# A change to a kernel

A Trainium2 kernel in raw Bass. Each change is traced through the code before it is run; then its result is given, and at the end why.

## The inputs

From the reference program:

~~~python
D_MODEL = 1024
BATCH = 1
SEQ = 512
DEPTH = 1
DN_HEADS = 8
DN_HEAD_DIM = 128
DN_DIM = DN_HEADS * DN_HEAD_DIM
DN_CHUNK = 64
CONV_WIDTH = 4
SGU_GROUPS = 8
SGU_GROUP_DIM = 128
SGU_DIM = SGU_GROUPS * SGU_GROUP_DIM
SGU_CHUNK = 128
N_GROUPS = 4
EXPERTS_PER_GROUP = 4
N_EXPERTS = N_GROUPS * EXPERTS_PER_GROUP
TOP_K_IN_GROUP = 2
EXPERT_FF = 256
DEEPNORM_ALPHA = (2.0 * DEPTH) ** 0.25
DEEPNORM_BETA = (8.0 * DEPTH) ** -0.25
LN_EPS = 1e-5
NORM_EPS = 1e-6
PROJ_SIZES = (3 * DN_DIM, DN_DIM, DN_HEADS, DN_HEADS, 2 * SGU_DIM, D_MODEL, D_MODEL)
PROJ_DIM = sum(PROJ_SIZES)
DEPTH_2 = 2
N_MIXERS = 2
BLOCK_Q = 128
EPS = 1e-6
FOX_HEADS = 16
FOX_HEAD_DIM = D_MODEL // FOX_HEADS
FOX_IN = 3 * D_MODEL + FOX_HEADS
FORGET_BIAS_INIT = 3.0
MLA_HEADS = 16
MLA_Q_RANK = 384
MLA_KV_RANK = 256
MLA_NOPE_DIM = 64
MLA_ROPE_DIM = 32
MLA_V_DIM = 64
MLA_QK_DIM = MLA_NOPE_DIM + MLA_ROPE_DIM
MLA_IN = MLA_Q_RANK + MLA_KV_RANK + MLA_ROPE_DIM
ROPE_THETA = 10000.0
D_EXPERT = 256
def setup_inputs(seed=0):
    out = dict(first_inputs(seed))
    for name, value in second_inputs(seed + 1).items():
        if name != "x":
            out[name + "_2"] = value
    return out
def setup_inputs(seed=0):
    import zlib
    import numpy as np
    out = dict(_drawn_inputs(seed))
    spreads = {}
    factors = {'sgu_ln_g': 3.916,
     'sgu_ln_b': 8.0,
     'router_group_b': 8.0,
     'router_expert_b': 8.0,
     'b_ada_2': 3.686,
     'mix_norm_2': 8.0,
     'ffn_norm_2': 3.396,
     'fox_q_norm_2': 8.0,
     'fox_k_norm_2': 8.0,
     'mla_q_lat_norm_2': 8.0,
     'mla_kv_lat_norm_2': 8.0,
     'mla_q_norm_2': 8.0,
     'mla_k_norm_2': 8.0,
     'moe_b_grp_2': 7.414,
     'moe_b_rt_2': 8.0}
    for name, (base, spread) in spreads.items():
        noise = np.random.default_rng([zlib.crc32(name.encode()), seed]).standard_normal(out[name].shape)
        drawn = base * np.exp(spread * noise) if base else spread * noise
        out[name] = __import__('jax').numpy.asarray(drawn.astype(out[name].dtype))
    for name, factor in factors.items():
        out[name] = (out[name] * factor).astype(out[name].dtype)
    return out
~~~

## The kernel

This version passes the check below. Parts that the changes do not touch are left out, as marked.

~~~python
from collections import namedtuple
from contextlib import ExitStack
import concourse.bass as bass
from concourse import mybir
ALU = mybir.AluOpType
ACT = mybir.ActivationFunctionType
F32 = mybir.dt.float32
I32 = mybir.dt.int32
X_AXIS = mybir.AxisListType.X
P = 128
BANK = 512
N_BANKS = 8
# ... lines 13 to 16 left out
        self.sem, self.made, self.at, self.due = sem, 0, 0, 0
# ... lines 18 to 25 left out
    def value(self, name, i=0):
        return i * len(self.names) + (self.base + self.names.index(name) + 1)
    def done(self, ins, name):
        assert self.names[self.at % len(self.names)] == name, (name, self.names[self.at % len(self.names)])
        self.at += 1
        ins.then_inc(self.sem, 1)
    def wait(self, eng, name, i=0):
        eng.wait_ge(self.sem, self.value(name, i))
Rows = namedtuple("Rows", "nth index late w1 w2 mod_loads y_in early")
class Weights:
    def __init__(self, ring, landed):
        self.ring, self.landed = ring, landed
        self.chunks, self.slots, self.ready, self.used = [], [], [], {}
# ... lines 39 to 51 stand in the diff
    def take(self, n):
        first = self.taken
        self.taken += n
        return range(first, first + n)
    def slot(self, chunk):
        return self.ring[self.slots[chunk]]
    def wait_landed(self, eng, chunk):
        eng.wait_ge(self.landed[self.slots[chunk]], self.ready[chunk])
    def mark_used(self, chunk, sem, value):
        self.used[chunk] = (sem, value)
# ... lines 62 to 64 left out
    def issue(self, sp, most=None):
        most = len(self.chunks) if most is None else most
        end = self.issued + most
        while self.issued < end and self.issued < len(self.chunks) and self.chunks[self.issued] is not None:
            old = self.before(self.issued)
            if old is not None:
# ... lines 71 to 78 stand in the diff
    T = S // P
    KD = DM // P
    H = D["a_log"].shape[1]
    CONV = D["conv_w"].shape[1]
    DN = H * D["dn_norm_g"].shape[1]
# ... lines 84 to 86 left out
    NG = D["router_group_w"].shape[2]
# ... lines 88 to 94 left out
    with ctx:
        def sb(name, shape, dt=F32):
            return ctx.enter_context(nc.sbuf_tensor(name, shape, dt))
        def sem(name):
            return ctx.enter_context(nc.semaphore(name))
        bank = [ctx.enter_context(nc.psum_tensor(f"bank{i}", [P, BANK], F32)) for i in range(N_BANKS)]
        ident = sb("ident", [P, P])
# ... lines 102 to 123 left out
        PE, AC, DV, PO = (Steps(sem(n)) for n in ("pe_steps", "act_steps", "dve_steps", "pool_steps"))
        loaded = sem("loaded")
        loads = [0]
        W = Weights(ring, [sem(f"slot{i}_landed") for i in range(RING)])
        def load(eng, dst, src):
            eng.dma_start(dst, src).then_inc(loaded, 16)
# ... lines 130 to 132 left out
        def rows(w):
            return w.rearrange("(k p) n -> p k n", p=P)
        def plan_cols(w, lo, hi, step=BANK, slots=None):
            k = w.shape[0] // P
            for c in range(lo, hi, step):
                n = min(step, hi - c)
                W.plan([(lambda s, k=k, n=n: s[:, 0:k * n].rearrange("p (k n) -> p k n", k=k), rows(w)[:, :, c:c + n])],
                       slots[(c - lo) // step] if slots else None)
# ... lines 141 to 144 left out
        def plan_experts(gate, up, down):
            for e in range(NE):
                gu = [(lambda s, i=i: s[:, :].rearrange("p (g k n) -> p g k n", g=2, k=KD)[:, i, :, :], rows8(w[e]))
                      for i, w in enumerate((gate, up))]
                dn = [(lambda s: s[:, 0:KF * DM].rearrange("p (k n) -> p k n", k=KF), rows(down[e]))]
# ... lines 150 to 156 stand in the diff
        plan_cols(w_in, 3 * DN, 4 * DN)
        plan_cols(w_in, GD_OFF, GD_OFF + DM)
        plan_cols(D["w_dn_out"][0], 0, DM)
# ... lines 160 to 230 left out
        def span(t, half=BANK):
# ... lines 232 to 241 left out
        NL = 7
# ... lines 243 to 315 left out
        with nc.Block() as block:
            @block.tensor
            def _(pe):
                def turn(b):
# ... lines 320 to 322 left out
                    for t in range(T):
                        last = nc.tensor.transpose(bank[4 + b % 4][:, t * P:(t + 1) * P], conv_out[b % 2][:, t * P:(t + 1) * P], ident[:, :])
# ... lines 325 to 331 stand in the diff
                    w = W.slot(chunk)[:, :].rearrange("p (k n) -> p k n", k=KD)
                    for k in range(KD):
# ... lines 334 to 336 left out
                    if b % 4 == 3:
                        W.mark_used(chunk, PE.sem, PE.value(("block", b)))
# ... lines 339 to 347 left out
            def _(dve):
                for b in range(NB):
                    acc, src = conv_acc[b % 2], bank[b % 4]
# ... lines 351 to 360 left out
            def _(act):
                for b in range(NB):
# ... lines 363 to 367 left out
                    dst = (q_tok, k_tok, vd_tok)[b // 8][:, :, (b % 8) * P:(b % 8 + 1) * P]
# ... lines 369 to 387 left out
            def _(sp):
                sp.dma_start(ab_w, rows(w_in)[:, :, 4 * DN:UV_OFF]).then_inc(ab_landed, 16)
# ... lines 390 to 416 left out
        with nc.Block() as block:
            @block.tensor
            def _(pe):
                for j, (n, t) in enumerate(jobs):
# ... lines 421 to 433 left out
                    if t == T - 1:
                        W.mark_used(ids[n], PE.sem, PE.value(("sum", n, t)))
            @block.vector
            def _(dve):
# ... lines 438 to 453 left out
                DV.done(nc.vector.tensor_scalar(tmp_a, a_in, -1.0, None, ALU.mult), "neg")
                DV.wait(dve, "neg")
# ... lines 456 to 528 left out
        with nc.Block() as block:
            @block.tensor
            def _(pe):
# ... lines 532 to 535 left out
                for j, (n, t) in enumerate(gate_jobs):
# ... lines 537 to 544 left out
                    if t == T - 1:
                        W.mark_used(ids[n], PE.sem, PE.value(("sum", n, t)))
# ... lines 547 to 568 left out
                def out_job(j):
# ... lines 570 to 581 left out
                    if t == T - 1:
                        W.mark_used(out_ids[n], PE.sem, PE.value(("out", n, t)))
# ... lines 584 to 655 left out
        HH = H // 2
        heads = lambda a: a.rearrange("p (h n) -> p h n", h=H)
        qT = heads(buf[3][:, 0:DM])
        kT, decT = heads(buf[3][:, 2048:3072]), heads(buf[3][:, 3072:4096])
        qk, negT, inv_t, inv = (heads(buf[5][:, i * DM:(i + 1) * DM]) for i in range(4))
        lev, r_rows, kd, vnew = (heads(buf[4][:, i * DM:(i + 1) * DM]) for i in range(4))
        gcol, gtot = sc[:, 448:456], sc[:, 456:464]
        e_g, e_tot, e_rest, g_key = (sc[:, 464 + 8 * i:472 + 8 * i] for i in range(4))
        st_h = heads(state[:, :])
        LV = range(1, NL)
        halves = range(2)
        HU = 2
        units = range(H // HU)
        z_id = W.take(1)[0]
        L_WIDE = 5
        narrow = [x for l in range(1, L_WIDE + 1) for u in units
                  for x in [("lev", l, u)] + ([("dinv", l, u - 1)] if u else [("dinv", l - 1, units[-1])] if l > 1 else [])] + [("dinv", L_WIDE, units[-1])]
        products = (narrow + [("turn", L_WIDE, u) for u in units] +
                    [(s, l, u) for l in range(L_WIDE + 1, NL) for s in ("lev", "dinv") for u in units])
# ... lines 675 to 684 stand in the diff
        for steps in (PE, DV):
            steps.without(len(halves))
        state_zeroed = sem("state_zeroed")
        UNIT_BANK = (2, 3, 4, 0)
        Z_AT = (2, 6, 7)
        QS_BANK, O_BANK, S_BANK, Z_BANK = (5, 6), (0, 1), (5, 6), 7
        b4 = lambda i: bank[i][:, :].rearrange("p (h n) -> p h n", h=HH)
        hs = lambda h: slice(HH * h, HH * h + HH)
        per_head = lambda a, n=H: bcast(a.unsqueeze(2), P, n, P)
        with nc.Block() as block:
            @block.tensor
            def _(pe):
# ... lines 697 to 701 left out
                for c in range(T):
# ... lines 703 to 717 left out
                    for h in range(H):
                        last = nc.tensor.transpose(bank[5 + h // HH][:, (h % HH) * P:(h % HH + 1) * P], heads(k_tok[:, c, :])[:, h, :], ident[:, :])
                    PE.done(last, "kT")
                    if not c:
# ... lines 722 to 728 stand in the diff
                            last = nc.tensor.matmul(bank[UNIT_BANK[u]][:, j * P:(j + 1) * P], kT[:, h, :], kT[:, h, :], start=True, stop=True)
                        PE.done(last, ("kk", u))
                    for h in halves:
# ... lines 732 to 739 left out
                    def level_product(l, u):
                        if l - 1 == L_WIDE:
                            AC.wait(pe, ("turn", l - 1, u), c)
                        else:
                            DV.wait(pe, ("turn", l - 1, u) if l > 1 else ("t0", u), c)
# ... lines 745 to 756 left out
                    for u in units:
                        DV.wait(pe, ("add", L_WIDE, u), c)
# ... lines 759 to 765 left out
                    DV.wait(pe, ("add", NL - 1, units[-1]), c)
# ... lines 767 to 794 left out
            def _(act):
                nc.scalar.preload_act_table_set("natural_log_exp_and_others")
                for c in range(T):
                    PE.wait(act, "qT", c)
# ... lines 799 to 801 left out
                    AC.done(nc.scalar.activation(sc[:, 448:464], bank[2][:, 0:2 * H], ACT.Copy), "g")
                    AC.wait(act, "g", c)
# ... lines 804 to 809 stand in the diff
                    us = lambda u: slice(HU * u, HU * u + HU)
                    for l in LV:
# ... lines 812 to 824 left out
            def _(dve):
                for c in range(T):
# ... lines 827 to 829 left out
                    DV.done(nc.vector.tensor_tensor(g_key, gcol, be_c, ALU.subtract), "g_key")
                    DV.wait(dve, "g_key", c)
                    DV.done(nc.vector.tensor_tensor(e_rest, gtot, g_key, ALU.subtract), "rest")
                    for h in halves:
# ... lines 834 to 842 stand in the diff
                        PE.wait(dve, ("kk", u), c)
                        DV.done(nc.vector.scalar_tensor_tensor(out=negT[:, two, :], in0=bank[UNIT_BANK[u]][:, 0:HU * P].rearrange("p (h n) -> p h n", h=HU),
                                                               scalar=-1.0, in1=decT[:, two, :], op0=ALU.mult, op1=ALU.mult), ("neg", u))
                        DV.wait(dve, ("neg", u), c)
                        PO.wait(dve, "eye", c)
                        DV.done(nc.vector.copy_predicated(inv_t[:, two, :], bcast(level_mask[:, 0, :].bitcast(I32).unsqueeze(1), P, HU, P),
# ... lines 849 to 858 stand in the diff
                                inv_t[:, HU * u:HU * u + HU, :], bcast(level_mask[:, l, :].bitcast(I32).unsqueeze(1), P, HU, P),
                                bank[UNIT_BANK[u]][:, 0:HU * P].rearrange("p (h n) -> p h n", h=HU)), ("add", l, u))
# ... lines 861 to 884 left out
            def _(pool):
                nc.gpsimd.memset(state[:, :], 0.0).then_inc(state_zeroed, 1)
                for c in range(T):
# ... lines 888 to 893 left out
                    AC.wait(pool, "rest", c)
                    PO.done(nc.gpsimd.tensor_tensor(kd, k_c, per_head(e_rest), ALU.mult), "kd")
                    DV.wait(pool, ("qk", 1), c)
# ... lines 897 to 899 left out
            def _(sp):
                W.mark_used(z_id, PE.sem, PE.value("z", T - 1))
# ... lines 902 to 917 left out
        pe_n, ac_n = [], [("square", t) for t in range(T)] + ["log", "inv"] + [("z", t) for t in range(T)]
        for j in range(len(zg_jobs)):
            pe_n += (turned(j - TURN_AT) if 0 <= j - TURN_AT < T else []) + sums(j, j + 1)
            ac_n += ([("kept", j - TURN_AT)] if 0 <= j - TURN_AT < T else []) + [drained(j)]
        dv_n = [("ssq", t) for t in range(T)] + ["eps"] + [("unit", t) for t in range(T)] + [("z", 0, t) for t in range(T)]
        dv_n += [("z", 1, 0), ("z", 1, 1), ("kept", 0), ("z", 1, 2), ("kept", 1), ("z", 1, 3), ("kept", 2), ("kept", 3)]
        stage(pe_n, ac_n, dv_n, [("gain", t) for t in range(T)])
        with nc.Block() as block:
            @block.tensor
            def _(pe):
                def job(j):
# ... lines 929 to 937 left out
                    if t == T - 1:
                        W.mark_used(ids[n], PE.sem, PE.value(("sum", n, t)))
# ... lines 940 to 1020 left out
        pe_n = [("sum",) + j for j in dn_jobs[:6]] + turned(0) + [("sum",) + dn_jobs[6]] + turned(1) + [("sum",) + dn_jobs[7]] + turned(2) + turned(3)
        dv_n = []
# ... lines 1023 to 1026 left out
        with nc.Block() as block:
            @block.tensor
            def _(pe):
                def job(j):
# ... lines 1031 to 1037 left out
                    if t == T - 1:
                        W.mark_used(ids[n], PE.sem, PE.value(("sum", n, t)))
# ... lines 1040 to 1093 left out
        E_in, E_pe, E_act, E_dve, E_out, E_is, E_row = (sem("extra_" + n) for n in ("landed", "pe", "act", "dve", "stored", "slots", "row"))
# ... lines 1095 to 1119 left out
        def moe(outT, gain, shift, gate_w, up_w, down_w, group_w, group_b, expert_w, expert_b, x_tok, y_in, early, late=None, mod=None):
# ... lines 1121 to 1123 left out
            NGR = NG + 1
# ... lines 1125 to 1128 left out
            slot_is, gt, ge, rk, first, second = f(0, 2 * T * P), f(0, 320), f(320, 320), f(640, 80), f(720, 80), f(800, 80)
# ... lines 1130 to 1161 left out
            L_PARTS = ((0, 2), (2, 3), (3, 4))
# ... lines 1163 to 1178 left out
            with nc.Block() as block:
# ... lines 1180 to 1594 left out
                def _(act):
# ... lines 1596 to 1613 left out
                    def load_down(e, par):
                        act.dma_start(w_dn[par], dr[:, bass.ds(e, 1), :, :].rearrange("p e k n -> p (e k) n")).then_inc(W.landed[2 + par], 16)
# ... lines 1616 to 1758 left out
        class Combine:
# ... lines 1760 to 1785 left out
            def all_stored(self, eng):
                for stored in y_stored:
                    eng.wait_ge(stored, 16 * NE // 2 * (self.rows.nth + 1))
            def gather(self, pool):
                self.all_stored(pool)
                for t in range(T):
                    rest = t in self.rows.early
                    for i in range(2):
                        at = self.rows.late if rest else self.rows.index
                        nc.gpsimd.indirect_dma_start(
                            out=self.rows.y_in[2 * t + i], out_offset=None, in_=y_rows[:, :],
                            in_offset=bass.IndirectOffsetOnAxis(ap=at[:, i * T + t:i * T + t + 1], axis=0),
                            bounds_check=ROWS - 1 if rest else None, oob_is_err=not rest).then_inc(gathered[2 * t + i], 16)
# ... lines 1799 to 1801 left out
            def sums(self, pe):
# ... lines 1803 to 1805 left out
                pe.wait_ge(loaded, self.rows.mod_loads)
# ... lines 1807 to 1873 left out
            def add(self, dve, t, of=(0, 1)):
# ... lines 1875 to 1877 left out
                for i in of:
                    w = (self.rows.w1, self.rows.w2)[i]
                    if i:
                        dve.wait_ge(DV.sem, DV.value(("add", t, 0)))
                    dve.wait_ge(gathered[2 * t + i], self.landed[2 * t + i])
                    DV.done(nc.vector.scalar_tensor_tensor(out=x, in0=self.rows.y_in[2 * t + i], scalar=w[:, t:t + 1], in1=x, op0=ALU.mult, op1=ALU.add), ("add", t, i))
            def statistics(self, dve, t):
                dve.wait_ge(DV.sem, DV.value(("add", t, 1)))
                for h in range(2):
                    DV.done(nc.vector.bn_stats(self.stats[t][:, 6 * h:6 * h + 6], resid[:, t, span(h)]), ("half", t, h))
                dve.wait_ge(DV.sem, DV.value(("half", t, 1)))
# ... lines 1889 to 1897 left out
        NHB = D["fox_b_f_2"].shape[1]
# ... lines 1899 to 1902 left out
        TURNED_HEADS = 3
        def attention(dk, q, k, v, turned_at, out_at, q_root, k_gain):
# ... lines 1905 to 1908 left out
            o_pair = T4(scr[:, 6 * BANK:7 * BANK], P)
            turned = [[work[0:dk, turned_at + (2 * i + m) * S:turned_at + (2 * i + m + 1) * S] for m in range(2)] for i in range(TURNED_HEADS)]
            outT = work[:, out_at:out_at + KD * S].rearrange("p (k s) -> p k s", k=KD)
            mx, inv = small[:, 64:128], small[:, 128:192]
            hd = range(NHB)
            units = [(h, t) for h in hd for t in range(T)]
            N = len(units)
            N_S = 3
            TURN_LAG, PV_LAG = 3, 4
            AHEAD = TURN_LAG - 1
            q_at = {T * (h - 2) + 3: h for h in range(2, NHB)}
            k_at = {T * (h - 1): h for h in range(2, NHB)}
            o_at = {T * h + 8: h for h in hd}
            out_turn_at = {T * h + 10: h // 2 for h in range(1, NHB, 2)}
            END = max(out_turn_at) + 1
            X = bank[3]
            first_banks = [(bank[3], bank[6]), (bank[7], bank[5])]
            pe_n, ac_n, dv_n = [], [], []
            for h in range(2):
                pe_n += [("q", h), ("k", h)]
# ... lines 1929 to 1943 stand in the diff
                @block.tensor
                def _(pe):
                    def turn_head(b, x, h, name):
                        for t in range(T):
                            last = nc.tensor.transpose(b[0:dk, t * P:(t + 1) * P], x[:, t, h, :], ident[:, :])
                        PE.done(last, name)
                    for h in range(2):
# ... lines 1951 to 1956 stand in the diff
                            if j >= 2:
                                AC.wait(pe, ("pT", j - 2))
# ... lines 1959 to 1963 left out
                        if i < N:
# ... lines 1965 to 1970 left out
                            qT, kT = turned[h % TURNED_HEADS]
                            PE.done(nc.tensor.matmul(bank[i % N_S][:, 0:(t + 1) * P], qT[:, t * P:(t + 1) * P], kT[:, 0:(t + 1) * P], start=True, stop=True), ("S", i))
                        if PV_LAG <= i < N + PV_LAG:
# ... lines 1974 to 1976 left out
                            if t == 0 and h >= 2:
                                DV.wait(pe, ("o", h - 2))
# ... lines 1979 to 2005 stand in the diff
                        PE.wait(act, ("q", h))
                        AC.done(nc.scalar.activation(turned[h % TURNED_HEADS][0], b[0:dk, :], ACT.Copy), ("q", h))
                    for h in range(2):
                        keep_q(first_banks[h][0], h)
                    for i in range(END):
                        if i < N:
                            h, t = units[i]
                            n = (t + 1) * P
                            DV.wait(act, ("neg" if q_root is None else "scaled", i))
                            if i >= 4:
                                PE.wait(act, ("turn", i - 4))
# ... lines 2017 to 2022 stand in the diff
                            PE.wait(act, ("turn", j))
# ... lines 2024 to 2035 stand in the diff
                        PE.wait(dve, ("k", h))
                        DV.done(nc.vector.tensor_scalar(turned[h % TURNED_HEADS][1], b[0:dk, :], k_gain[0:dk, :], None, ALU.mult), ("k", h))
                    for h in range(2):
# ... lines 2039 to 2044 stand in the diff
                            PE.wait(dve, ("S", i))
                            DV.done(nc.vector.tensor_tensor(d, d, mask, ALU.add), ("mask", i))
                            DV.wait(dve, ("mask", i))
                            DV.done(nc.vector.reduce_max(mx[:, i:i + 1], bank[i % N_S][:, 0:(t + 1) * P], X_AXIS, negate=True), ("neg", i))
                            if q_root is not None:
# ... lines 2050 to 2057 stand in the diff
                            r = inv[:, T * h:T * (h + 1)]
                            PE.wait(dve, ("pv", T * h + T - 1))
# ... lines 2060 to 2086 left out
        squares = [work[:, 4 * 4096 + i * BANK:4 * 4096 + (i + 1) * BANK] for i in range(4)]
        HPC = BANK // FD
# ... lines 2089 to 2099 left out
        job_acts = lambda j: ([("q_square", j)] if j < NQK else []) + [("drained", j)]
        pe_n = cb_a.sum_names() + cb_a.turn_names(0) + [("sum", 0, 0)] + cb_a.turn_names(1) + [("sum", 1, 0), ("sum", 0, 1)] + cb_a.turn_names(2)
        pe_n += [("sum", 1, 1), ("sum", 0, 2)] + cb_a.turn_names(3) + [("sum",) + jobs[j] for j in range(5, 8)]
        ac_n = cb_a.row_names() + cb_a.ln_root_names(0) + cb_a.norm_names(0) + cb_a.keep_names(0, 0) + cb_a.ln_root_names(1) + cb_a.norm_names(1)
        ac_n += job_acts(0) + cb_a.ln_root_names(2) + cb_a.keep_names(1, 0) + cb_a.norm_names(2) + job_acts(1) + cb_a.ln_root_names(3) + job_acts(2)
        ac_n += cb_a.keep_names(2, 0) + cb_a.norm_names(3) + job_acts(3) + cb_a.keep_names(3, 0) + job_acts(4) + job_acts(5) + job_acts(6) + job_acts(7)
        dv_n = cb_a.add_names(0) + cb_a.stat_names(0) + cb_a.ln_names(0) + cb_a.first_names() + cb_a.add_names(1) + cb_a.keep_names(0, 1) + cb_a.stat_names(1) + cb_a.ln_names(1)
# ... lines 2107 to 2121 left out
        with nc.Block() as block:
# ... lines 2123 to 2133 left out
            def _(pe):
# ... lines 2135 to 2147 left out
                def job(j):
# ... lines 2149 to 2160 left out
                    if t == T - 1:
                        W.mark_used(ids[n], PE.sem, PE.value(("sum", n, t)))
# ... lines 2163 to 2181 left out
            def _(act):
                nc.scalar.preload_act_table_set("natural_log_exp_and_others")
                def drain(j):
# ... lines 2185 to 2190 left out
                    AC.done(nc.scalar.activation(qkv_f[n // 2][:, t, span(n % 2, HPC), 0:FD], f_bank(j)[:, :].rearrange("p (h n) -> p h n", h=HPC), ACT.Copy), ("drained", j))
# ... lines 2192 to 2225 left out
            def _(dve):
# ... lines 2227 to 2246 left out
                for j, (n, t) in enumerate(jobs):
                    if j < NQK:
                        lo = t * NHB + (n % 2) * HPC
                        AC.wait(dve, ("q_square", j))
                        DV.done(nc.vector.reduce_sum(roots[n // 2][:, lo:lo + HPC], squares[j % 4].rearrange("p (h n) -> p h n", h=HPC), X_AXIS), ("ssq", j))
                    if j == F_AT:
# ... lines 2253 to 2255 left out
                        DV.done(nc.vector.tensor_scalar(f_abs, f_in, -1.0, None, ALU.mult), "neg")
                        DV.wait(dve, "neg")
# ... lines 2258 to 2293 left out
        QK = D["mla_q_norm_2"].shape[1]
# ... lines 2295 to 2297 left out
        WQ = NHB * QK
        V0, QT0 = 2 * T * WQ, 2 * T * WQ + T * NHB * DVO
        q_m, k_m = (T4(work[:, i * T * WQ:(i + 1) * T * WQ], WQ) for i in range(2))
# ... lines 2301 to 2303 left out
        KQ, KK = QR // P, KR // P
# ... lines 2305 to 2310 left out
        PAIR = NHB // 2
        rt = [work[:, R1 + i * PAIR * HALF:R1 + (i + 1) * PAIR * HALF].rearrange("p (h n) -> p h n", h=PAIR) for i in range(4)]
        R2 = R1 + 4 * PAIR * HALF
        squares = [work[:, R2 + i * PAIR * QK:R2 + (i + 1) * PAIR * QK] for i in range(2)]
# ... lines 2315 to 2317 left out
        q_root, k_root = small[:, 0:T * NHB], small[:, 192:192 + T * NHB]
        kv_ssq, rope_ssq, q_ssq, kv_inv, kv_inv2, q_inv, q_inv2 = (small[:, 256 + 4 * i:256 + 4 * i + T] for i in range(7))
# ... lines 2320 to 2330 left out
        in_ids, kv_id, uq_ids = W.take(2), W.take(1)[0], W.take(2)
        NKV = 4
        kv_jobs = [(t, n) for t in range(T) for n in range(NKV)]
        q_jobs = [(p, t) for p in range(2) for t in range(T)]
        HPB = BANK // P
# ... lines 2336 to 2338 left out
        turn_banks = (bank[6], bank[7])
        lat_names = {0: lambda t: [("kv_ssq", t), ("rope_ssq", t), ("lat", 0, t)], 1: lambda t: [("q_ssq", t), ("lat", 1, t)]}
# ... lines 2341 to 2355 stand in the diff
        dv_n += [("turned_lat", 0, 1), ("turned_lat", 1, 1)] + cb_b.keep_names(3, 1) + [("turned_lat", 0, 2), ("turned_lat", 0, 3), "kv_eps", "rope_eps"]
        dv_n += [("turned_lat", 1, 2), ("turned_lat", 1, 3), "q_eps", "kv_inv2", "q_inv2"] + [("table", i) for i in range(8)] + [("krot", i) for i in range(6)]
        unit_names = lambda t: [("k_both", t), ("k_nope", t), ("k_rope", t)]
        for j, (t, n) in enumerate(kv_jobs):
            dv_n += [("k", j), ("k_ssq", j)]
# ... lines 2361 to 2367 stand in the diff
        with nc.Block() as block:
            @block.sync
# ... lines 2370 to 2384 left out
            def _(pe):
                def latent(i, t):
# ... lines 2387 to 2398 left out
                    if t == T - 1:
                        W.mark_used(in_ids[i], PE.sem, PE.value(("lat", i, t)))
                def turn_lat(i, t):
                    first, blocks = (KQ, KK) if i == 0 else (0, KQ)
# ... lines 2403 to 2444 left out
                W.mark_used(kv_id, PE.sem, PE.value(("kv", len(kv_jobs) - 1)))
                half = PAIR * QK // 2
                for j, (p, t) in enumerate(q_jobs):
                    if t == 0:
                        W.wait_landed(pe, uq_ids[p])
                    w = W.slot(uq_ids[p])[:, 0:KQ * PAIR * QK].rearrange("p (k n) -> p k n", k=KQ)
                    if j < 4:
                        DV.wait(pe, ("k", len(kv_jobs) - N_BANKS + 2 * j + 1))
                    else:
                        AC.wait(pe, ("q_square", j - 4))
                    for h in range(2):
# ... lines 2456 to 2464 stand in the diff
                nc.scalar.preload_act_table_set("natural_log_exp_and_others")
                def keep_kv(t):
# ... lines 2467 to 2473 left out
                def keep_q(t):
                    b = bank[2 + t % 2]
                    PE.wait(act, ("lat", 1, t))
                    if t:
                        AC.wait(act, ("lat", 1, t - 1))
                    AC.done(A(lat_sq2, b[:, 0:QR], ACT.Square, accum_out=q_ssq[:, t:t + 1]), ("q_ssq", t))
                    AC.done(A(lat[:, t, 0:QR], b[:, 0:QR], ACT.Copy), ("lat", 1, t))
# ... lines 2481 to 2506 left out
                for j, (t, n) in enumerate(kv_jobs):
                    kv = bank[j % N_BANKS][:, :].rearrange("p (h n) -> p h n", h=HPB)
                    PE.wait(act, ("kv", j))
# ... lines 2510 to 2513 left out
                    if n == NKV - 1:
                        r = k_root[:, t * NHB:(t + 1) * NHB]
                        DV.wait(act, ("k_eps", t))
# ... lines 2517 to 2523 stand in the diff
                        ins = A(q_m[:, t, (2 * p + h) * half:(2 * p + h + 1) * half], bank[2 * (j % 4) + h][:, 0:half], ACT.Copy)
                    AC.done(ins, ("q_copy", j))
                    DV.wait(act, ("q_ssq", j - 2) if j >= 2 else ("k_ssq", len(kv_jobs) - 2 + j))
# ... lines 2527 to 2532 stand in the diff
                AC.done(A(q_root, q_root, ACT.Exp, scale=-0.5), "q_exp")
            @block.vector
            def _(dve):
                V = nc.vector
                def keep_turned(i, t):
                    first, blocks = (KQ, KK) if i == 0 else (0, KQ)
# ... lines 2539 to 2610 left out
                for j, (t, n) in enumerate(kv_jobs):
                    kv = bank[j % N_BANKS][:, :].rearrange("p (h n) -> p h n", h=HPB)
                    lo = t * NHB + n * HPB
# ... lines 2614 to 2620 left out
                    if j in UNIT_AT:
                        unit(UNIT_AT[j])
# ... lines 2623 to 2638 stand in the diff
                    DV.done(V.tensor_tensor(x1, rt[0], rt[1], ALU.subtract), ("rope", j, 4))
                    DV.done(V.tensor_tensor(x2, rt[2], rt[3], ALU.add), ("rope", j, 5))
                    if j == 0:
                        DV.wait(dve, ("rope", 0, 5))
                        unit(T - 1)
                AC.wait(dve, "q_exp")
                DV.done(V.scalar_tensor_tensor(out=T4(q_root, NHB), in0=T4(q_root, NHB), scalar=QK ** -0.5, in1=per_t(q_inv), op0=ALU.mult, op1=ALU.mult), "q_root")
# ... lines 2646 to 2682 left out
    for name, value in inputs.items():
# ... lines 2684 to 2690 left out
~~~

## The check

Each version is built for the chip and then run in the instruction-level simulator with its race detector on. The run must end, and the outputs must be finite and agree with the reference within bounds. A version can fail by a data race, a semaphore race, a deadlock, NaN or inf, wrong values, a read of memory that it has not written, or a refusal by the build. The simulator fills memory that was never written with NaN and refuses most reads of bytes that still belong to an earlier tile.

## Change 1, to the kernel above

~~~diff
--- before.py
+++ after.py
@@ -39,13 +39,16 @@
         self.count = [0] * RING
         self.issued = self.taken = 0
         self.turn = 1
-    def plan(self, parts, slot=None, by_loop=False):
+        self.own = []
+    def plan(self, parts, slot=None, by_loop=False, own=None):
         if slot is None:
             self.turn = 1 - self.turn
             slot = self.turn
         self.chunks.append(parts)
         self.slots.append(slot)
-        self.count[slot] += 16 * len(parts)
+        if own is None:
+            self.count[slot] += 16 * len(parts)
+        self.own.append(own)
         if by_loop:
             self.chunks[-1] = None
         self.ready.append(self.count[slot])
@@ -71,8 +74,9 @@
                 if old not in self.used:
                     return
                 sp.wait_ge(*self.used[old])
-            for dst, src in self.chunks[self.issued]:
-                sp.dma_start(dst(self.slot(self.issued)), src).then_inc(self.landed[self.slots[self.issued]], 16)
+            own = self.own[self.issued]
+            for i, (dst, src) in enumerate(self.chunks[self.issued]):
+                sp.dma_start(dst(self.slot(self.issued)), src).then_inc(own[i] if own else self.landed[self.slots[self.issued]], 16)
             self.issued += 1
 def build(nc, D, OUT, stop=None):
     S, DM = D["x"].shape[1], D["x"].shape[2]
@@ -150,7 +154,10 @@
                 W.plan(gu, e % 2, by_loop=e >= 2)
                 W.plan(dn, 2 + e % 2, by_loop=e >= 2)
         w_in = D["w_in"][0]
-        plan_cols(w_in, 0, 3 * DN)
+        first_landed = [sem(f"first_landed{i}") for i in range(2)]
+        W.plan([(lambda s, i=i: s[:, 0:KD * BANK].rearrange("p (k n) -> p k n", k=KD)[:, :, 2 * P * i:2 * P * (i + 1)],
+                 rows(w_in)[:, :, 2 * P * i:2 * P * (i + 1)]) for i in range(2)], own=first_landed)
+        plan_cols(w_in, BANK, 3 * DN)
         plan_cols(w_in, UV_OFF, UV_OFF + 2 * SG * P)
         plan_cols(w_in, GD_OFF + DM, GD_OFF + 2 * DM)
         plan_cols(D["w_sgu_out"][0], 0, DM)
@@ -325,7 +332,9 @@
                     PE.done(last, ("turned", b))
                 for b in range(NB):
                     chunk = ids[b // 4]
-                    if b % 4 == 0:
+                    if b in (0, 2):
+                        pe.wait_ge(first_landed[b // 2], 16)
+                    if b >= 4 and b % 4 == 0:
                         W.wait_landed(pe, chunk)
                     if b >= 4:
                         DV.wait(pe, ("tap3", b - 4))
@@ -675,10 +684,11 @@
         assert L_WIDE + 1 == NL - 1 and 2 << L_WIDE > P // 4 >= 1 << L_WIDE
         pe_n = (["qT", "sums", "kT"] + [("kk", u) for u in units] + [("qk", h) for h in halves] + products +
                 [(s, h) for s in ("ks", "qs") for h in halves] + [("vn", h) for h in halves] + ["z"] + [(s, h) for s in ("o", "s") for h in halves])
-        ac_n = ([("qT", 0), ("qT", 1), "g", "e", "rest", "decay"] +
+        ac_n = ([("qT", 0), ("qT", 1), "g", "e", "rest", ("kT", 0), ("kT", 1), "decay"] +
                 [(s, l, h) for l in LV for s in ("lev",) + (("turn",) if l == L_WIDE else ()) for h in units] + [("vn", h) for h in halves] + ["z"])
-        dv_n = (["g_key", "rest", ("diff", 0), ("diff", 1), "clip", ("kT", 0), ("kT", 1)] + [(s, u) for u in units for s in ("neg", "first", "t0")] +
-                [("qk", h) for h in halves] + [(s, l, h) for l in LV for h in units for s in ("add",) + (("turn",) if l < L_WIDE else ())] +
+        dv_n = (["g_key", "rest", ("diff", 0), ("diff", 1), "clip"] + [(s, u) for u in units for s in ("neg", "first", "t0")] +
+                [(s, l, h) for l in range(1, NL - 1) for h in units for s in ("add",) + (("turn",) if l < L_WIDE else ())] +
+                [("qk", h) for h in halves] + [("add", NL - 1, h) for h in units] +
                 [(s, h) for h in halves for s in ("rk", "r")] + [(s, h) for s in ("oq", "sg", "o", "s") for h in halves])
         po_n = ["eye", "kd", "causal"]
         stage(pe_n, ac_n, dv_n, po_n, rounds=T)
@@ -722,7 +732,7 @@
                         W.wait_landed(pe, z_id)
                     z_products(c, Z_AT[0] if c else 0, Z_AT[1])
                     AC.wait(pe, ("qT", 1), c)
-                    DV.wait(pe, ("kT", 1), c)
+                    AC.wait(pe, ("kT", 1), c)
                     for u in units:
                         for j in range(HU):
                             h = HU * u + j
@@ -804,6 +814,9 @@
                     AC.done(nc.scalar.activation(sc[:, 464:480], sc[:, 448:464], ACT.Exp), "e")
                     DV.wait(act, "rest", c)
                     AC.done(nc.scalar.activation(e_rest, e_rest, ACT.Exp), "rest")
+                    PE.wait(act, "kT", c)
+                    for h in halves:
+                        AC.done(nc.scalar.activation(kT[:, hs(h), :], b4(5 + h), ACT.Copy), ("kT", h))
                     DV.wait(act, "clip", c)
                     AC.done(nc.scalar.activation(decT, decT, ACT.Exp), "decay")
                     two = lambda u: bank[UNIT_BANK[u]][:, 0:HU * P].rearrange("p (h n) -> p h n", h=HU)
@@ -834,9 +847,6 @@
                         DV.done(nc.vector.tensor_tensor(decT[:, hs(h), :], b4(h), per_head(g_key[:, hs(h)], HH), ALU.subtract), ("diff", h))
                     DV.wait(dve, ("diff", 1), c)
                     DV.done(nc.vector.tensor_scalar(decT, decT, 0.0, None, ALU.min), "clip")
-                    PE.wait(dve, "kT", c)
-                    for h in halves:
-                        DV.done(nc.vector.tensor_copy(kT[:, hs(h), :], b4(5 + h)), ("kT", h))
                     AC.wait(dve, "decay", c)
                     for u in units:
                         two = slice(HU * u, HU * u + HU)
@@ -849,10 +859,10 @@
                                                           negT[:, two, :]), ("first", u))
                         DV.wait(dve, ("first", u), c)
                         DV.done(nc.vector.transpose(inv[:, two, :], inv_t[:, two, :]), ("t0", u))
-                    for h in halves:
-                        PE.wait(dve, ("qk", h), c)
-                        DV.done(nc.vector.tensor_tensor(qk[:, hs(h), :], b4(5 + h), decT[:, hs(h), :], ALU.mult), ("qk", h))
                     for l in LV:
+                        for h in halves if l == NL - 1 else ():
+                            PE.wait(dve, ("qk", h), c)
+                            DV.done(nc.vector.tensor_tensor(qk[:, hs(h), :], b4(5 + h), decT[:, hs(h), :], ALU.mult), ("qk", h))
                         for u in units:
                             PE.wait(dve, ("dinv", l, u), c)
                             DV.done(nc.vector.copy_predicated(
@@ -1929,15 +1939,15 @@
                 ac_n += [("q", h)]
                 dv_n += [("k", h)]
             for i in range(END):
+                pe_n += ([("q", q_at[i])] if i in q_at else []) + ([("k", k_at[i])] if i in k_at else []) + ([("out", out_turn_at[i])] if i in out_turn_at else [])
                 pe_n += [("turn", i - TURN_LAG)] if TURN_LAG <= i < N + TURN_LAG else []
                 pe_n += [("S", i)] if i < N else []
                 pe_n += [("pv", i - PV_LAG)] if PV_LAG <= i < N + PV_LAG else []
-                pe_n += ([("q", q_at[i])] if i in q_at else []) + ([("k", k_at[i])] if i in k_at else []) + ([("out", out_turn_at[i])] if i in out_turn_at else [])
                 ac_n += [("exp", i)] if i < N else []
+                ac_n += ([("q", q_at[i + AHEAD])] if i + AHEAD in q_at else []) + ([("out", out_turn_at[i + AHEAD])] if i + AHEAD in out_turn_at else [])
                 ac_n += [("pT", i - 1)] if 1 <= i < N + 1 else []
-                ac_n += ([("q", q_at[i + AHEAD])] if i + AHEAD in q_at else []) + ([("out", out_turn_at[i + AHEAD])] if i + AHEAD in out_turn_at else [])
+                dv_n += [("k", k_at[i])] if i in k_at else []
                 dv_n += ([("mask", i), ("neg", i)] + ([] if q_root is None else [("scaled", i)])) if i < N else []
-                dv_n += [("k", k_at[i])] if i in k_at else []
                 dv_n += [("inv", o_at[i]), ("o", o_at[i])] if i in o_at else []
             stage(pe_n, ac_n, dv_n, ["mask0", "mask"])
             with nc.Block() as block:
@@ -1951,6 +1961,27 @@
                         turn_head(first_banks[h][0], q, h, ("q", h))
                         turn_head(first_banks[h][1], k, h, ("k", h))
                     for i in range(END):
+                        if i in q_at:
+                            if q_at[i] >= 5 and q_at[i] % 2:
+                                pe.wait_ge(AC.sem, AC.value(("out", (q_at[i] - 5) // 2)))
+                            else:
+                                AC.wait(pe, ("q", 0))
+                            if q_at[i] > 2:
+                                pe.wait_ge(DV.sem, DV.value(("k", q_at[i] - 1)))
+                            turn_head(X, q, q_at[i], ("q", q_at[i]))
+                        if i in k_at:
+                            pe.wait_ge(AC.sem, AC.value(("q", k_at[i])))
+                            turn_head(X, k, k_at[i], ("k", k_at[i]))
+                        if i in out_turn_at:
+                            p = out_turn_at[i]
+                            DV.wait(pe, ("o", 2 * p + 1))
+                            if 2 * p + 4 < NHB:
+                                pe.wait_ge(DV.sem, DV.value(("k", 2 * p + 4)))
+                            else:
+                                AC.wait(pe, ("out", p - 1))
+                            for t in range(T):
+                                last = nc.tensor.transpose(X[:, t * P:(t + 1) * P], o_pair[:, t, :], ident[:, :])
+                            PE.done(last, ("out", p))
                         if TURN_LAG <= i < N + TURN_LAG:
                             j = i - TURN_LAG
                             AC.wait(pe, ("exp", j))
@@ -1979,27 +2010,6 @@
                             for s in range(t + 1):
                                 last = nc.tensor.matmul(bank[6 + h % 2][:, t * DVO:(t + 1) * DVO], pT[j % 2][:, s, :], v[:, s, h, :], start=(s == 0), stop=(s == t))
                             PE.done(last, ("pv", j))
-                        if i in q_at:
-                            if q_at[i] >= 5 and q_at[i] % 2:
-                                pe.wait_ge(AC.sem, AC.value(("out", (q_at[i] - 5) // 2)))
-                            else:
-                                AC.wait(pe, ("q", 0))
-                            if q_at[i] > 2:
-                                pe.wait_ge(DV.sem, DV.value(("k", q_at[i] - 1)))
-                            turn_head(X, q, q_at[i], ("q", q_at[i]))
-                        if i in k_at:
-                            pe.wait_ge(AC.sem, AC.value(("q", k_at[i])))
-                            turn_head(X, k, k_at[i], ("k", k_at[i]))
-                        if i in out_turn_at:
-                            p = out_turn_at[i]
-                            DV.wait(pe, ("o", 2 * p + 1))
-                            if 2 * p + 4 < NHB:
-                                pe.wait_ge(DV.sem, DV.value(("k", 2 * p + 4)))
-                            else:
-                                AC.wait(pe, ("out", p - 1))
-                            for t in range(T):
-                                last = nc.tensor.transpose(X[:, t * P:(t + 1) * P], o_pair[:, t, :], ident[:, :])
-                            PE.done(last, ("out", p))
                 @block.scalar
                 def _(act):
                     def keep_q(b, h):
@@ -2017,6 +2027,12 @@
                             at = t * NHB + h
                             AC.done(nc.scalar.activation(sx[i % 4][:, 0:n], bank[i % N_S][:, 0:n], ACT.Exp, bias=mx[:, i:i + 1],
                                                          scale=1.0 if q_root is None else q_root[:, at:at + 1]), ("exp", i))
+                        if i + AHEAD in q_at:
+                            keep_q(X, q_at[i + AHEAD])
+                        if i + AHEAD in out_turn_at:
+                            p = out_turn_at[i + AHEAD]
+                            PE.wait(act, ("out", p))
+                            AC.done(nc.scalar.activation(outT[:, p, :], X[:, :], ACT.Copy), ("out", p))
                         if 1 <= i < N + 1:
                             j = i - 1
                             n = units[j][1] + 1
@@ -2024,12 +2040,6 @@
                             if j >= 2:
                                 PE.wait(act, ("pv", j - 2))
                             AC.done(nc.scalar.activation(pT[j % 2][:, 0:n, :], bank[4 + j % 2][:, 0:n * P].rearrange("p (s n) -> p s n", s=n), ACT.Copy), ("pT", j))
-                        if i + AHEAD in q_at:
-                            keep_q(X, q_at[i + AHEAD])
-                        if i + AHEAD in out_turn_at:
-                            p = out_turn_at[i + AHEAD]
-                            PE.wait(act, ("out", p))
-                            AC.done(nc.scalar.activation(outT[:, p, :], X[:, :], ACT.Copy), ("out", p))
                 @block.vector
                 def _(dve):
                     def keep_k(b, h):
@@ -2039,6 +2049,8 @@
                         keep_k(first_banks[h][1], h)
                     PO.wait(dve, "mask")
                     for i in range(END):
+                        if i in k_at:
+                            keep_k(X, k_at[i])
                         if i < N:
                             h, t = units[i]
                             d = bank[i % N_S][:, t * P:(t + 1) * P]
@@ -2050,8 +2062,6 @@
                                 at = t * NHB + h
                                 DV.wait(dve, ("neg", i))
                                 DV.done(nc.vector.tensor_tensor(mx[:, i:i + 1], mx[:, i:i + 1], q_root[:, at:at + 1], ALU.mult), ("scaled", i))
-                        if i in k_at:
-                            keep_k(X, k_at[i])
                         if i in o_at:
                             h = o_at[i]
                             sums = T4(bank[6 + h % 2][:, 0:T * DVO], DVO)
@@ -2341,15 +2351,16 @@
         pe_n = cb_b.sum_names() + cb_b.turn_names(0) + [("lat", 0, 0)] + cb_b.turn_names(1) + [("lat", 1, 0), ("turned_lat", 0, 0), ("lat", 0, 1), ("turned_lat", 1, 0)]
         pe_n += cb_b.turn_names(2) + [("lat", 1, 1), ("turned_lat", 0, 1), ("lat", 0, 2), ("turned_lat", 1, 1)] + cb_b.turn_names(3)
         pe_n += [("lat", 0, 3), ("turned_lat", 0, 2), ("lat", 1, 2), ("turned_lat", 0, 3), ("lat", 1, 3), ("turned_lat", 1, 2), ("turned_lat", 1, 3)]
-        pe_n += [("kv", j) for j in range(len(kv_jobs))] + [("q", j) for j in range(len(q_jobs))]
+        pe_n += [("kv", j) for j in range(len(kv_jobs))] + [("q", j) for j in range(len(q_jobs) - 1)] + [("q_half", h) for h in range(2)]
         ac_n = cb_b.row_names() + cb_b.norm_names(0) + cb_b.keep_names(0, 0) + cb_b.norm_names(1) + cb_b.norm_names(2) + lat_names[0](0) + cb_b.keep_names(1, 0)
         ac_n += lat_names[1](0) + cb_b.norm_names(3) + lat_names[0](1) + cb_b.keep_names(2, 0) + lat_names[1](1) + lat_names[0](2) + cb_b.keep_names(3, 0)
         ac_n += lat_names[0](3) + lat_names[1](2) + lat_names[1](3) + ["sin", "cos", ("kvq_log", 0), ("kvq_inv", 0), ("kvq_log", 1), ("kvq_inv", 1)]
         for j, (t, n) in enumerate(kv_jobs):
             ac_n += [("k_square", j), ("v", j)]
             ac_n += [("k_log", t), ("k_root", t)] if n == NKV - 1 else []
-        for j in range(len(q_jobs)):
+        for j in range(len(q_jobs) - 1):
             ac_n += [("q_copy", j), ("q_square", j)]
+        ac_n += [("half_square", 0), ("half_copy", 0), ("half_square", 1), ("half_copy", 1)]
         ac_n += ["q_log", "q_exp"]
         dv_n = cb_b.add_names(0) + cb_b.first_names() + cb_b.add_names(1)[:1] + cb_b.keep_names(0, 1) + cb_b.add_names(1)[1:] + cb_b.add_names(2) + cb_b.keep_names(1, 1) + cb_b.add_names(3)
         dv_n += [("turned_lat", 0, 0), ("turned_lat", 1, 0), "k_gain", "one"] + links("rope", 13) + ["cos_in"] + cb_b.keep_names(2, 1)
@@ -2361,7 +2372,7 @@
             dv_n += [("k_eps", t)] if n == NKV - 1 else []
             dv_n += unit_names(UNIT_AT[j]) if j in UNIT_AT else []
         for j in range(len(q_jobs)):
-            dv_n += [("q_ssq", j)] + (["q_mean", "q_eps2"] if j == len(q_jobs) - 1 else []) + [("rope", j, i) for i in range(6)]
+            dv_n += ([("q_ssq", j)] if j < len(q_jobs) - 1 else [("half_ssq", 0), ("half_ssq", 1), "q_mean", "q_eps2"]) + [("rope", j, i) for i in range(6)]
             dv_n += unit_names(T - 1) if j == 0 else []
         dv_n += ["q_root"]
         stage(pe_n, ac_n, dv_n, links("freq", HALF) + ["ones_v"])
@@ -2456,9 +2467,12 @@
                         for k in range(KQ):
                             last = nc.tensor.matmul(bank[2 * (j % 4) + h][:, 0:half], latT[:, k, t * P:(t + 1) * P], w[:, k, h * half:(h + 1) * half],
                                                     start=(k == 0), stop=(k == KQ - 1))
-                    PE.done(last, ("q", j))
+                        if j == len(q_jobs) - 1:
+                            PE.done(last, ("q_half", h))
+                    if j < len(q_jobs) - 1:
+                        PE.done(last, ("q", j))
                     if t == T - 1:
-                        W.mark_used(uq_ids[p], PE.sem, PE.value(("q", j)))
+                        W.mark_used(uq_ids[p], PE.sem, PE.value(("q", j) if j < len(q_jobs) - 1 else ("q_half", 1)))
             @block.scalar
             def _(act):
                 A = nc.scalar.activation
@@ -2517,7 +2531,7 @@
                         AC.done(A(r, r, ACT.Ln), ("k_log", t))
                         AC.wait(act, ("k_log", t))
                         AC.done(A(r, r, ACT.Exp, scale=-0.5), ("k_root", t))
-                for j, (p, t) in enumerate(q_jobs):
+                for j, (p, t) in enumerate(q_jobs[:-1]):
                     half = PAIR * QK // 2
                     PE.wait(act, ("q", j))
                     for h in range(2):
@@ -2527,6 +2541,13 @@
                     for h in range(2):
                         ins = A(squares[j % 2][:, h * half:(h + 1) * half], bank[2 * (j % 4) + h][:, 0:half], ACT.Square)
                     AC.done(ins, ("q_square", j))
+                j, (p, t) = len(q_jobs) - 1, q_jobs[-1]
+                for h in range(2):
+                    src = bank[2 * (j % 4) + h][:, 0:half]
+                    PE.wait(act, ("q_half", h))
+                    DV.wait(act, ("q_ssq", j - 2))
+                    AC.done(A(squares[j % 2][:, h * half:(h + 1) * half], src, ACT.Square), ("half_square", h))
+                    AC.done(A(q_m[:, t, (2 * p + h) * half:(2 * p + h + 1) * half], src, ACT.Copy), ("half_copy", h))
                 DV.wait(act, "q_eps2")
                 AC.done(A(q_root, q_root, ACT.Ln), "q_log")
                 AC.wait(act, "q_log")
@@ -2623,16 +2644,24 @@
                 per_t = lambda a: bcast(a.unsqueeze(2), P, T, NHB)
                 for j, (p, t) in enumerate(q_jobs):
                     lo = t * NHB + p * PAIR
-                    AC.wait(dve, ("q_square", j))
-                    DV.done(V.reduce_sum(q_root[:, lo:lo + PAIR], squares[j % 2].rearrange("p (h n) -> p h n", h=PAIR), X_AXIS), ("q_ssq", j))
-                    if j == len(q_jobs) - 1:
-                        DV.wait(dve, ("q_ssq", j))
+                    if j < len(q_jobs) - 1:
+                        AC.wait(dve, ("q_square", j))
+                        DV.done(V.reduce_sum(q_root[:, lo:lo + PAIR], squares[j % 2].rearrange("p (h n) -> p h n", h=PAIR), X_AXIS), ("q_ssq", j))
+                    else:
+                        n = PAIR // 2
+                        for h in range(2):
+                            AC.wait(dve, ("half_square", h))
+                            DV.done(V.reduce_sum(q_root[:, lo + n * h:lo + n * (h + 1)],
+                                                 squares[j % 2][:, n * QK * h:n * QK * (h + 1)].rearrange("p (h n) -> p h n", h=n), X_AXIS), ("half_ssq", h))
+                        DV.wait(dve, ("half_ssq", 1))
                         DV.done(V.tensor_tensor(T4(q_root, NHB), T4(q_root, NHB), per_t(q_inv2), ALU.mult), "q_mean")
                         DV.wait(dve, "q_mean")
                         DV.done(V.tensor_scalar(q_root, q_root, EPS, None, ALU.add), "q_eps2")
                     x = heads_of(q_m[:, t, :], NHB)[:, p * PAIR:(p + 1) * PAIR, :]
                     x1, x2 = x[:, :, NOPE:NOPE + HALF], x[:, :, NOPE + HALF:QK]
                     DV.wait(dve, ("k_rope", T - 2 + j) if j < 2 else ("rope", j - 1, 5))
+                    if j == len(q_jobs) - 1:
+                        AC.wait(dve, ("half_copy", 1))
                     for m, (a, out) in enumerate(((x1, rt[0]), (x2, rt[1]), (x1, rt[2]), (x2, rt[3]))):
                         DV.done(V.tensor_tensor(out, a, bcast(T4(table[m], HALF)[:, t, :].unsqueeze(1), P, PAIR, HALF), ALU.mult), ("rope", j, m))
                     DV.wait(dve, ("rope", j, 3))
~~~

### Trace

1. Hunks in order.
 - `Weights.plan` gains `own`; an owned chunk adds nothing to `count[slot]`, and `issue` increments `own[i]` instead.
 - The first `w_in` chunk becomes two DMAs of 256 columns, on `first_landed0/1`.
 - PE: waits at b = 0 and b = 2 use the new semaphores.
 - Chunk stage: the step lists move `("kT", h)` from DVE to ACT and the DVE `("qk", h)` steps to just before level NL-1. PE waits for `AC ("kT", 1)`; the copies read banks 5 and 6 and write `kT`.
 - `attention`: q/k/out turns move ahead of turn/S/pv on PE, with matching moves on ACT and DVE (bank 3).
 - MLA: the last q job splits into `q_half`, `half_square`, `half_copy` and `half_ssq`.

2. Do the ring counts still agree? `turn` starts at 1, so the owned chunk takes slot 0 with ready 0. Columns 512 to 3072 give five chunks on slots 1,0,1,0,1, the same slots as before. The second slot 0 chunk is now ready at 16, and 16 is what `landed[0]` reaches after its one DMA. The counts agree.

3. Can PE read half a chunk early? b = 0 and 1 need columns 0:256, guarded by `first_landed[0]` at 16. b = 2 and 3 need 256:512, guarded by `first_landed[1]` at 16. Each semaphore has one DMA. The lambda binds `i=i`. b = 4 goes through `W.wait_landed`. Closed on the printed lines.

4. The `kT` copies on ACT. `PE.wait(act, "kT", c)` precedes both copies, so banks 5 and 6 are filled; it also follows all of the previous round's PE steps, so old PE readers of `kT` are finished. ACT may read PSUM and write SBUF. The name order g, e, rest, kT 0, kT 1, decay matches the code. The kk products read `kT` after `AC.wait(pe, ("kT", 1), c)`. The new data is in place.

5. The removed wait carried more than `kT`. The old line was `DV.wait(pe, ("kT", 1), c)`, and DVE's list was g_key, rest, diff 0, diff 1, clip, kT 0, kT 1. Meeting it therefore showed that both diffs had completed. What do the diffs read? `DV.done(nc.vector.tensor_tensor(decT[:, hs(h), :], b4(h), ...), ("diff", h))`: diff 0 reads all of bank 0, diff 1 all of bank 1. What do the kk products write? `bank[UNIT_BANK[u]][:, j * P:(j + 1) * P]` with `UNIT_BANK = (2, 3, 4, 0)`: u = 3 writes bank 0, columns 0:256.

6. Does the new wait still order diff 0 before kk 3? For c = 0, `AC ("kT", 1)` is ACT's seventh step. The printed ACT waits before it are PE `"qT"`, AC `"g"`, DV `"rest"` and PE `"kT"`. DV `"rest"` is DVE step 2, while diff 0 is step 3. `DV.wait(act, "clip", c)`, which would cover the diffs, stands after the kT copies. So ACT reaches kT 1 with only DVE step 2 known complete.

7. Could another PE wait close it? Before kk the printed lines are `W.wait_landed(pe, z_id)`, `z_products(...)`, `AC.wait(pe, ("qT", 1), c)` and the new AC wait; the loop then goes straight to the matmul. `z_products` is left out; its named result is `Z_BANK` 7, drained by ACT, and nothing printed gives it a need for `("diff", 0)`. kk 0 to 2 write banks 2, 3 and 4 and contain no wait in the printed loop. Thus PE's write of bank 0 for u = 3 and DVE's read of bank 0 for diff 0 have no path between them, in every round. Usually diff 0 would finish earlier in time, but no semaphore says so. The Trainium skill's PSUM page asks for semaphore guards by bank and quadrant, and says a TensorE write beside a VectorE read of one bank collides.

8. Bank 2 asked the same way: kk 0 writes it after ACT's `"g"` read of columns 0:16. `"g"` precedes kT 1 on ACT, so that pair is ordered. Banks 3 and 4 have no newly unguarded printed reader.

9. The delayed qk. PE waits `("add", NL-1, 3)` before the later products, and the DVE qk steps precede that add, so qs writes to banks 5 and 6 stay ordered. Level products use UNIT_BANK where printed; the L_WIDE turn's bank is left out. Pool's `DV.wait(pool, ("qk", 1), c)` is met later, and no printed level wait needs Pool's `"causal"`, so no cycle appears.

10. Attention. At i = 3 PE turns q for head 2; its `AC.wait(pe, ("q", 0))` is already met. ACT drains that turn at i = 1, because AHEAD is 2. ACT at i = 1 now waits for PE q 2, which PE reaches after S 2. S 2 uses bank 2 of three and needs no ACT step beyond the early exps. k for head 2 at i = 4 waits for ACT q 2. For out 0 at i = 14, ACT drains at i = 12, ahead of pT 11. PE at i = 14 first needs DV `("o", 1)`, which DVE issues at i = 12 after pv 7; PE issues pv 7 at i = 11. Its turn 11 would come after out 0, so pT 11 is not needed by it. No cycle is seen.

11. MLA last job, j = 7: banks 6 and 7, `squares[1]`. ACT waits DV `("q_ssq", 5)` before overwriting, and DVE sums each half after its square. The rope waits `("half_copy", 1)` before touching `q_m`. `mark_used` names `("q_half", 1)`, which exists. Each half is 4 heads of QK, matching `half = PAIR * QK // 2`. Closed.

12. Weighing. Every other change closes on printed lines or shows no fault. The transfer of `kT` to ACT drops the only printed ordering between diff 0's read of bank 0 and kk 3's write of it. That follows from semaphore values on every schedule, beginning in round 0. The forecast is that the race detector reports a PSUM data race on bank 0; the remaining chance of passing rests on an unseen wait inside `z_products`.

Verdict before the run: it fails with a data race (chance of passing: 6 in 100).

### Result

The version failed with a data race.

~~~text
PsumBankConflict: PSUM bank conflict (core 0): PE WRITE(bank0) and the earlier DVE READ(bank0) both use PSUM bank 0, partitions 0-31, and nothing orders them: the earlier instruction is DVE instruction #252 and engine PE is only synchronized with DVE instructions through #251.
Prior Instruction I-3246 : DVE TensorTensor out=[dt.float32@work_set+15360:[[28672, 128], [1, 512]]] in=[dt.float32@bank0_set:[[512, 128], [1, 512]], dt.float32@small_set+488:[[512, 128], [1, 4], [0, 128]]] op=AluOpType.subtract  update:S[dve_steps]++1
Current Instruction I-1953 :  PE Matmult out=[dt.float32@bank0_set:[[512, 128], [1, 128]]] in=[dt.float32@work_set+15104:[[28672, 128], [1, 128]], dt.float32@work_set+15104:[[28672, 128], [1, 128]]] start_tensor_calc=True stop_tensor_calc=True tile_size=(128, 128) tile_position=(0, 0) 
~~~

## Trying a fix

Steps 5 to 7 found this fault. The DVE read #252, writing `decT` at 15360 from bank 0, is `("diff", 0)`; the PE write is the first matmul of `("kk", 3)`, with `kT` head 6 at 15104. PE knows DVE only through #251, `"rest"`. PE needs the diffs' completion back.

~~~diff
--- before.py
+++ after.py
@@ -734,4 +734,5 @@
                     AC.wait(pe, ("qT", 1), c)
                     AC.wait(pe, ("kT", 1), c)
+                    DV.wait(pe, ("diff", 1), c)
                     for u in units:
                         for j in range(HU):
~~~

Both diffs precede the awaited count in every round, so bank 0 is free before any kk product. The old wait stood later in DVE's list, so this one should close no cycle, and it adds no step to a count. The main risk is the delayed qk read of banks 5 and 6: the left-out lines of the `L_WIDE` turn might write those banks, a conflict the first fault would have hidden. Passing is more likely than not. Chance of passing: 83 in 100.

The patched version passed the check.

The pass confirms that the added wait orders diff 0's read before kk 3's write; the patched version was not run on a chip. It cures the fault but adds more order than needed: kk 0 to 2 write banks 2, 3 and 4, yet now wait for both diffs. By the printed lines, a wait for `("diff", 0)` before u = 3 would do. The forecast's `L_WIDE` risk was a guess at left-out lines; no conflict was reported.

## Why change 1 failed

Each engine here counts its own steps in order on one step semaphore, so a wait for one step also proves every earlier step of that engine. Moving the wait to another engine's semaphore drops whatever else it proved, unless another wait still covers it. Before the change these lines were protected because both diffs stood before `("kT", 1)` in DVE's list. By the Trainium skill's PSUM page, a TensorE write and a VectorE read of one bank and quadrant at once raise `PSUM_COLLISION` and can return wrong data. A chip could go wrong if the two overlap, and also if the write came first, since `("diff", 0)` would then read kk products.

The trace in hindsight. The verdict was right. Step 6 decided it, with step 5 supplying the pair. Step 7 rested on the left-out body of `z_products`; the result settles that no hidden wait there ordered the pair. Its aside "Usually diff 0 would finish earlier in time" is a guess that nothing shown tests, and the conclusion does not need it. Step 9 also leaned on left-out level-product lines. The patched version, which differs from the failing one only by the added wait, supports the closures in steps 2, 3, 9, 10 and 11 as far as the simulator checks.

To carry over. When a producer moves to another engine and its consumer's wait moves with it, list every earlier step of the old engine that the old wait covered. Check what those steps read or write against what the consumer's engine touches after the wait, and restore the order only where no other wait gives it. In PSUM, compare by bank and quadrant, as the PSUM page's guard rule asks.
